# A change to a kernel

A Trainium2 kernel in raw Bass. Each change is traced through the code before it is run; then its result is given, and at the end why.

## The inputs

From the reference program:

~~~python
D_MODEL = 1024
BATCH = 1
SEQ = 512
DEPTH = 1
N_HEADS = 8
HEAD_DIM = 64
ATTN_WIDTH = N_HEADS * HEAD_DIM
IDX_HEADS = 4
IDX_DIM = 64
TOPK_MAX = 256
Q_BLOCK = 128
POOL_WINDOWS = (2, 4, 8, 16)
POOL_GROUPS = 4
POOL_GROUP_DIM = 128
POOL_WIDTH = POOL_GROUPS * POOL_GROUP_DIM
D_FF = 2816
CONV_WIDTH = 3
EPS = 1e-6
N_MOD = 6
IN_SIZES = (ATTN_WIDTH, ATTN_WIDTH, ATTN_WIDTH,
            IDX_HEADS * IDX_DIM, IDX_DIM, IDX_HEADS,
            POOL_WIDTH,
            D_MODEL, D_MODEL)
IN_TOTAL = sum(IN_SIZES)
kernel_name = "hybrid_dsa_pool_convffn_block"
_drawn_inputs = setup_inputs
def setup_inputs(seed: int = 0) -> dict:
    key = jax.random.key(seed)
    ks = jax.random.split(key, 20)
    f = jnp.float32
    D = D_MODEL
    nrm = lambda k, shape, fan: jax.random.normal(k, shape, f) * (fan ** -0.5)
    return {
        "x": jax.random.normal(ks[0], (BATCH, SEQ, D), f),
        "c": jax.random.normal(ks[1], (BATCH, D), f),
        "w_ada": nrm(ks[2], (DEPTH, D, N_MOD * D), D) * 0.5,
        "b_ada": jax.random.normal(ks[3], (DEPTH, N_MOD * D), f) * 0.02,
        "norm1_g": 1.0 + 0.05 * jax.random.normal(ks[4], (DEPTH, D), f),
        "w_in": nrm(ks[5], (DEPTH, D, IN_TOTAL), D),
        "q_norm_g": 1.0 + 0.05 * jax.random.normal(ks[6], (DEPTH, HEAD_DIM), f),
        "k_norm_g": 1.0 + 0.05 * jax.random.normal(ks[7], (DEPTH, HEAD_DIM), f),
        "w_attn_br": nrm(ks[8], (DEPTH, ATTN_WIDTH, D), ATTN_WIDTH),
        "w_pool_grp": nrm(ks[9], (DEPTH, POOL_GROUPS, POOL_GROUP_DIM, POOL_GROUP_DIM), POOL_GROUP_DIM),
        "pool_scale": 1.0 + 0.1 * jax.random.normal(ks[10], (DEPTH, POOL_WIDTH), f),
        "w_pool_br": nrm(ks[11], (DEPTH, POOL_WIDTH, D), POOL_WIDTH),
        "w_out": nrm(ks[12], (DEPTH, D, D), D),
        "norm2_g": 1.0 + 0.05 * jax.random.normal(ks[13], (DEPTH, D), f),
        "w_up": nrm(ks[14], (DEPTH, D, 2 * D_FF), D),
        "conv_w": nrm(ks[15], (DEPTH, CONV_WIDTH, 2 * D_FF), CONV_WIDTH),
        "conv_b": jax.random.normal(ks[16], (DEPTH, 2 * D_FF), f) * 0.02,
        "w_down": nrm(ks[17], (DEPTH, D_FF, D), D_FF),
    }
def setup_inputs(seed=0):
    import zlib
    import numpy as np
    out = dict(_drawn_inputs(seed))
    spreads = {}
    factors = {'norm1_g': 3.005,
     'q_norm_g': 8.0,
     'k_norm_g': 8.0,
     'pool_scale': 3.569,
     'norm2_g': 3.736,
     'conv_b': 8.0}
    for name, (base, spread) in spreads.items():
        noise = np.random.default_rng([zlib.crc32(name.encode()), seed]).standard_normal(out[name].shape)
        drawn = base * np.exp(spread * noise) if base else spread * noise
        out[name] = __import__('jax').numpy.asarray(drawn.astype(out[name].dtype))
    for name, factor in factors.items():
        out[name] = (out[name] * factor).astype(out[name].dtype)
    return out
~~~

## The kernel

This version passes the check below. Parts that the changes do not touch are left out, as marked.

~~~python
from contextlib import ExitStack
import concourse.bass as bass
from concourse import mybir
F32 = mybir.dt.float32
F32R = mybir.dt.float32r
ALU = mybir.AluOpType
ACT = mybir.ActivationFunctionType
AX_X = mybir.AxisListType.X
P = 128
S, D, FF = 512, 1024, 2816
H, HD = 8, 64
IH = 4
TOPK = 128
TAPS = 3
EPS = 1e-6
NT = S // P
KD = D // P
KA = H * HD // P
KF = FF // P
NPAIR = H // 2
WINDOWS = (2, 4, 8, 16)
PAD = 16
# ... lines 23 to 31 left out
NSTAGE = 3
# ... lines 33 to 39 left out
STEPS = NT * H
SLOTS = STEPS + 5
ORDER = (0, 3, 1, 2)
# ... lines 43 to 48 stand in the diff
    if t < STEPS:
        p, n = divmod(t // 2, 4)
        return ("gp" if n < 2 else "pb", 2 * p + n % 2), "low" if t % 2 else "high"
    return {STEPS: (("ga", 0), "high"), STEPS + 1: (("ga", 0), "low"),
            STEPS + 3: (("ga", 1), "high"), STEPS + 4: (("ga", 1), "low")}.get(t)
class Schedule:
    def __init__(self):
        self.items = []
        self.units = []
        self.unit = {}
# ... lines 59 to 79 left out
    def group(self, g):
        self.units.append((1, g))
        self.item_of.append(None)
        self.unit["mg", g] = len(self.units) - 1
        self.opens((("mg", g), "dve"))
    def pair(self, w, kind, m, c0, nk, drain):
        self.load(w, (c0 + m * P,), 0, nk, [(kind, m), (kind, m + 1)])
        self.opens(((kind, m), drain), ((kind, m + 1), drain))
def schedule():
    s = Schedule()
    s.pair("in", "qi", 0, C_QI, KD, "dve")
    s.load("in", (C_KI,), 0, KD, [("kw", 0)])
    s.opens((("kw", 0), "dve"))
    for kind, c0, drain in (("q", C_Q, "dve"), ("k", C_K, "act")):
# ... lines 94 to 101 stand in the diff
        if m % 2 == 0:
            s.items.append(("w", "in", ((C_U if kind == "u" else C_V) + m * P,), 0, KD))
            s.last_use.append(None)
            staged[kind] = len(s.items) - 1
        s.units.append((KD, m % 2))
        s.item_of.append(staged[kind])
        s.unit[kind, m] = len(s.units) - 1
        s.opens(((kind, m), "act"))
        if m % 2:
            s.last_use[staged[kind]] = ("unit", len(s.units))
# ... lines 112 to 127 left out
        for k0 in range(0, KF, KD):
# ... lines 129 to 133 left out
def build_layer(nc, x, c, w_ada, b_ada, norm1_g, w_in, q_norm_g, k_norm_g, w_attn_br, w_pool_grp, pool_scale,
                w_pool_br, w_out, norm2_g, w_up, conv_w, conv_b, w_down, out):
    sch = schedule()
# ... lines 137 to 151 left out
    with ExitStack() as ctx:
# ... lines 153 to 164 left out
        ident = place("ident", [P, P], F32)
# ... lines 166 to 170 left out
        qgain = place("qgain", [P, 1], F32)
# ... lines 172 to 177 left out
        wi = place("wi", [P, NT * IH], F32)
# ... lines 179 to 184 left out
        hT = place("hT", [P, 2, KD, S], F32R)
# ... lines 186 to 188 left out
        def arena(name, shape, dt, kb):
            return place(name, shape, dt, base + int(kb * K1))
# ... lines 191 to 197 left out
                      for j, n in enumerate((2 * q, 2 * q + 1))] for q in range(KD // 2)]
        qT = arena("qT", [P, 2, KA, S], F32R, 0)
        kT = arena("kT", [P, 2, KA, S], F32R, 16)
# ... lines 201 to 211 stand in the diff
        iscore = arena("iscore", [P, NPAIRS - P], F32, 93)
        work = arena("work", [P, NPAIRS - P], F32, 97.5)
# ... lines 214 to 225 stand in the diff
        araw = arena("araw", [P, S], F32, 101)
        macc = arena("macc", [P, D], F32, 103)
        nrm = arena("nrm", [P, 2, S], F32, 97)
# ... lines 229 to 237 left out
        banks = [ctx.enter_context(nc.psum_tensor(f"bank{n}", [P, S], F32)) for n in range(8)]
        SC, PT, OB = banks[3:5], banks[5:7], banks[7]
# ... lines 240 to 252 left out
        drained = {"act": sem("drained_act"), "dve": sem("drained_dve")}
# ... lines 254 to 285 left out
        part_hi = sem("part_hi")
        wi_t = sem("wi_t")
        wi_row = sem("wi_row")
        wi_ok = sem("wi_ok")
        i_dot = sem("i_dot")
        i_relu = sem("i_relu")
        i_sum = sem("i_sum")
# ... lines 293 to 298 left out
        pad_ok = sem("pad_ok")
# ... lines 300 to 328 left out
        class Progress:
            def __init__(self, eng, step):
                self.eng, self.step, self.n, self.last = eng, step, {}, None
            def did(self, ins, signal=None):
                signal = self.step if signal is None else signal
                self.n[id(signal)] = self.n.get(id(signal), 0) + 1
                ins.then_inc(signal, 1)
                self.last = (signal, self.n[id(signal)])
                return self.last
            def settle(self, mark=None):
                signal, n = mark or self.last
                self.eng.wait_ge(signal, n)
        def bank(name):
            return banks[sch.chunk[name] % NBANK]
        def await_chunk(eng, name):
            eng.wait_ge(used, sch.unit[name] + 1)
        def await_drained(eng, name):
            who, n = drained_count[sch.chunk[name]]
            eng.wait_ge(drained[who], n)
        def await_bank(eng, name):
            if sch.chunk[name] >= NBANK:
                who, n = drained_count[sch.chunk[name] - NBANK]
                eng.wait_ge(drained[who], n)
# ... lines 352 to 373 left out
        def _(sp):
            def load_item(n):
                item = sch.items[n]
                if n >= NSTAGE:
                    kind, count = sch.last_use[n - NSTAGE]
                    sp.wait_ge({"mod": mod_sum, "unit": low}[kind], count)
# ... lines 380 to 385 left out
                _, w, columns, k0, k1 = item
                if len(columns) == 2:
                    for part, c0 in enumerate(columns):
                        sp.dma_start(slot[:, part * WU:(part + 1) * WU].rearrange("p (k n) -> p k n", n=P),
                                     weights[w][:, k0:k1, c0:c0 + P]).then_inc(stage_in[n % NSTAGE], 16)
# ... lines 391 to 393 left out
                sp.dma_start(slot[:, 0:(k1 - k0) * wide].rearrange("p (k n) -> p k n", n=wide),
                             weights[w][:, k0:k1, c0:c0 + wide]).then_inc(stage_in[n % NSTAGE], 16)
# ... lines 396 to 406 left out
            for r, src in ((V_Q, q_norm_g), (V_K, k_norm_g)):
                for half in range(2):
                    sp.dma_start(rows[r:r + 1, 0, half * HD:(half + 1) * HD], src).then_inc(rows_in, 16)
# ... lines 410 to 415 left out
            sp.dma_start(wgrp[:, :, :], w_pool_grp[0].rearrange("g c d -> c g d")).then_inc(wgrp_in, 16)
# ... lines 417 to 428 left out
        def _(pool):
            pool.memset(ident[:, :], 0.0).then_inc(consts, 1)
            pool.memset(cap[:, :], -TAKEN_BELOW).then_inc(consts, 1)
# ... lines 432 to 435 left out
            pool.iota(invn[:, :], [[1, PAD]], base=1, channel_multiplier=0,
                      allow_small_or_imprecise_dtypes=True).then_inc(consts, 1)
            pool.wait_ge(consts, 6)
            pool.affine_select(out=ident[:, :], in_=ident[:, :], compare_op=ALU.not_equal, fill=1.0, base=0,
                               pattern=[[-1, P]], channel_multiplier=1).then_inc(consts, 1)
            pool.affine_select(out=cap[:, :], in_=cap[:, :], compare_op=ALU.is_ge, fill=FUTURE, base=0,
                               pattern=[[-1, P]], channel_multiplier=1).then_inc(consts, 1)
            pool.affine_select(out=halves[:, 0:1], in_=halves[:, 0:1], compare_op=ALU.is_gt, fill=0.0, base=HD,
                               pattern=[[0, 1]], channel_multiplier=-1).then_inc(consts, 1)
            pool.affine_select(out=halves[:, 1:2], in_=halves[:, 1:2], compare_op=ALU.is_ge, fill=0.0, base=-HD,
# ... lines 446 to 453 stand in the diff
                    n = summed[0]
                    pool.wait_ge(high, n + 1)
                    if n >= NRING:
                        pool.wait_ge(used, n - NRING + 1)
                    pool.tensor_tensor(unit_split(n, 1), unit_source(n), unit_split(n, 0).bitcast(F32),
                                       ALU.subtract).then_inc(low, 1)
                    summed[0] += 1
# ... lines 461 to 470 stand in the diff
                        pool.wait_ge(w_step, adds[0])
                    dst = wsum[0] if src is not wsum[0] else wsum[1]
                    last = 2 * have == WINDOWS[g]
                    ins = pool.tensor_tensor(dst[:, 2 * have - 1:], src[:, 2 * have - 1:],
                                             src[:, have - 1:PAD + S - have], ALU.add)
                    if last:
                        ins.then_inc(w_ok, 1)
                    else:
                        ins.then_inc(w_step, 1)
                        adds[0] += 1
                    src, have = dst, 2 * have
            def pooled_low(g):
                pool.wait_ge(p_hi, g + 1)
                pool.tensor_tensor(pooled[:, 1, :], pmean[:, :], pooled[:, 0, :].bitcast(F32),
                                   ALU.subtract).then_inc(p_lo, 1)
            def k_low(m):
                pool.wait_ge(k_hi, m + 1)
                pool.tensor_tensor(kT[:, 1, m, :], knorm[:, m % 2, :], kT[:, 0, m, :].bitcast(F32),
# ... lines 489 to 514 stand in the diff
            me = Progress(act, act_step)
            made = [0]
            def high_parts(upto):
                while made[0] < min(upto, len(sch.units)):
# ... lines 519 to 555 left out
            def h_high(which, shift):
                act.wait_ge(mod_ok, shift + (2 if shift == 0 else 1))
                for k in range(KD):
                    act.wait_ge(n_ok, which * KD + k + 1)
                    me.did(act.activation(hT[:, 0, k, :], nrm[:, k % 2, :], ACT.Identity,
                                          bias=mod[:, shift * KD + k:shift * KD + k + 1]), h_hi)
            h_high(0, 0)
            for m in range(2):
                chunk(("qi", m))
                me.did(act.activation(qiT[:, 0, m, :], bank(("qi", m))[:, :], ACT.Copy), part_hi)
            chunk(("kw", 0))
            b = bank(("kw", 0))
# ... lines 568 to 594 stand in the diff
                                      PT[m % 2][:, :].rearrange("p (t h d) -> p t h d", t=NT, h=2), ACT.Copy), v_hi)
            def v_raw(m):
                chunk(("v", m))
                if m >= 2:
                    act.wait_ge(v_t, m - 1)
                me.did(act.activation(vraw[:, m % 2, :], bank(("v", m))[:, :], ACT.Copy), drained["act"])
            def mixed(g):
                name = ("mg", g)
                chunk(name)
                me.did(act.activation(mix[:, 0, g, :], bank(name)[:, :], ACT.Copy,
                                      scale=vec[:, V_POOL + g:V_POOL + g + 1]), part_hi)
# ... lines 606 to 616 left out
            def u_raw(g):
                chunk(("u", g))
                if g >= 2:
                    act.wait_ge(p_ok, g - 1)
                me.did(act.activation(u[g % 2][:, PAD:PAD + S], bank(("u", g))[:, :], ACT.Copy), drained["act"])
            def pooled_high(g):
                act.wait_ge(p_ok, g + 1)
                if g:
                    act.wait_ge(used, sch.unit["mg", g - 1] + 1)
                me.did(act.activation(pooled[:, 0, :], pmean[:, :], ACT.Copy), p_hi)
            u_raw(0)
            act.wait_ge(qk_mean, 1)
# ... lines 629 to 659 stand in the diff
                if t == 0:
                    act.wait_ge(sel_ok, NT - 1)
                if t >= 2:
                    act.wait_ge(exp_ok, t - 1)
                me.did(act.activation(logit[:, t % 2, 0:n], dsel[:, offset(i):offset(i + 1)], ACT.Copy,
                                      scale=alibi[:, i * H + h:i * H + h + 1]), linear)
            alibi_terms(0)
            def gate(n):
# ... lines 668 to 670 left out
                me.did(act.activation(tga[:, n % 2, :], bank(("ga", n))[:, :], ACT.Tanh, scale=0.5), drained["act"])
            for t in range(SLOTS):
# ... lines 673 to 691 left out
                if 2 <= t < STEPS + 2:
                    n = (step_of(t - 2)[1] + 1) * P
                    act.wait_ge(prob_t, t - 1)
                    if t == 2:
                        act.wait_ge(k_lo, KA)
# ... lines 697 to 703 left out
                if t and filler(t - 1) and filler(t - 1)[1] == "low":
                    name = filler(t - 1)[0]
                    chunk(name)
                    if name[0] == "gp":
                        me.did(act.activation(ypool[:, name[1], :], bank(name)[:, :], ACT.Tanh, scale=0.5),
                               drained["act"])
# ... lines 710 to 722 left out
            for m in range(KD):
                chunk(("wo", m))
                await_drained(act, ("wo", m))
# ... lines 726 to 731 left out
            def last_tap(kind, m, y):
                col = m if kind == "ua" else KF + m
                chunk((kind, m))
                me.did(act.activation(y[:, m % 2, :], bank((kind, m))[:, :], ACT.Identity,
                                      bias=conv[:, TAPS * 2 * KF + col:TAPS * 2 * KF + col + 1],
                                      scale=conv[:, (TAPS - 1) * 2 * KF + col:(TAPS - 1) * 2 * KF + col + 1]), y_tap)
# ... lines 738 to 740 left out
            for m in range(KF):
# ... lines 742 to 747 left out
                await_drained(act, ("ua", m))
# ... lines 749 to 760 left out
        def _(dve):
# ... lines 762 to 845 left out
            def low_of(out_ap, full, hi, signal):
                me.did(dve.tensor_tensor(out_ap, full, hi.bitcast(F32), ALU.subtract), signal)
            for m in range(2):
                dve.wait_ge(part_hi, m + 1)
                low_of(qiT[:, 1, m, :], bank(("qi", m))[:, :], qiT[:, 0, m, :], drained["dve"])
            dve.wait_ge(part_hi, 4)
            b = bank(("kw", 0))
            me.did(dve.tensor_tensor(kiT[HD:P, 1, :], b[0:HD, :], kiT[0:HD, 0, :].bitcast(F32), ALU.subtract))
            low_of(kiT[0:HD, 1, :], b[0:HD, :], kiT[0:HD, 0, :], drained["dve"])
            dve.wait_ge(wi_t, 1)
# ... lines 856 to 876 stand in the diff
                    src = work if rounds[0] else iscore
                    me.settle()
                    found = [me.did(dve.max(top8[:, i, :], row_of(src, i))) for i in range(1, NT)]
                    for i in range(1, NT):
                        me.settle(found[i - 1])
# ... lines 882 to 897 stand in the diff
                dve.wait_ge(v_hi, m + 1)
                low_of(vS[:, :, 2 * m:2 * m + 2, 1, :], PT[m % 2][:, :].rearrange("p (t h d) -> p t h d", t=NT, h=2),
                       vS[:, :, 2 * m:2 * m + 2, 0, :], v_lo)
            def mixed(g):
                dve.wait_ge(part_hi, 4 + KA + g + 1)
                me.did(dve.scalar_tensor_tensor(out=mix[:, 1, g, :], in0=bank(("mg", g))[:, :],
                                                scalar=vec[:, V_POOL + g:V_POOL + g + 1], in1=mix[:, 0, g, :].bitcast(F32),
                                                op0=ALU.mult, op1=ALU.subtract), drained["dve"])
            def pool_mean(g):
                window = WINDOWS[g]
                src, own = wsum[g % 2], u[g % 2]
                dve.wait_ge(w_ok, g + 1)
                if g:
                    dve.wait_ge(p_lo, g)
                me.did(dve.scalar_tensor_tensor(out=pmean[:, window - 1:], in0=src[:, PAD + window - 1:],
                                                scalar=1.0 / window, in1=own[:, PAD + window - 1:],
                                                op0=ALU.mult, op1=ALU.subtract))
                me.did(dve.tensor_tensor(pmean[:, 0:window - 1], src[:, PAD:PAD + window - 1], invn[:, 0:window - 1],
                                         ALU.mult))
                me.settle()
                me.did(dve.tensor_tensor(pmean[:, 0:window - 1], pmean[:, 0:window - 1], own[:, PAD:PAD + window - 1],
                                         ALU.subtract), p_ok)
            def k_normed(m):
                dve.wait_ge(kroot_t, m + 1)
                if m >= 2:
                    dve.wait_ge(k_lo, m - 1)
                me.did(dve.scalar_tensor_tensor(out=knorm[:, m % 2, :], in0=kraw[:, m, :], scalar=vec[:, V_K:V_K + 1],
                                                in1=SC[m % 2][:, :], op0=ALU.mult, op1=ALU.mult), kn_ok)
            top_rounds(1)
            dve.wait_ge(qk_root, 1)
            me.did(dve.reciprocal(stat[:, 2, :], stat[:, 1, :]), qk_inv)
            for h in range(H):
                me.did(dve.tensor_scalar(alibi[:, :].rearrange("p (t h) -> p h t", h=H)[:, h, :],
                                         stat[:, 1, :].rearrange("p (t h) -> p h t", h=2 * H)[:, h, :],
# ... lines 932 to 948 stand in the diff
                me.did(dve.tensor_scalar(dsel[:, offset(i):offset(i + 1)], row_of(work, i), TAKEN_BELOW, BIG,
                                         ALU.is_gt, ALU.mult))
            me.settle()
# ... lines 952 to 961 stand in the diff
                if t >= 7 and t % NT == 3:
                    h = t // NT - 1
                    dve.wait_ge(head_lo, h + 1)
                    r = (h % 2) * HD
                    me.did(dve.tensor_tensor(araw[r:r + HD, :], OB[0:HD, :], araw[r:r + HD, :], ALU.add), head_ok)
                if t < STEPS:
# ... lines 968 to 971 left out
                    me.did(dve.tensor_tensor_reduce(logit[:, t % 2, 0:n], logit[:, t % 2, 0:n], SC[t % 2][:, 0:n],
# ... lines 973 to 992 left out
                if t and filler(t - 1) and filler(t - 1)[1] == "low" and filler(t - 1)[0][0] == "pb":
# ... lines 994 to 996 left out
                    dve.wait_ge(drained["act"], drained_count[sch.chunk["gp", m]][1])
                    me.did(dve.scalar_tensor_tensor(out=ypool[:, m, :], in0=ypool[:, m, :], scalar=1.0,
                                                    in1=bank(name)[:, :], op0=ALU.add, op1=ALU.mult),
                           drained["dve"])
# ... lines 1001 to 1009 left out
            for m in range(KD):
# ... lines 1011 to 1013 left out
                dve.wait_ge(drained["act"], drained_count[sch.chunk["ga", m]][1])
                if m >= 2:
                    dve.wait_ge(m_lo, m - 1)
                me.did(dve.scalar_tensor_tensor(out=msum[:, m % 2, :], in0=tga[:, m % 2, :], scalar=1.0,
                                                in1=bank(("ab", m))[:, :], op0=ALU.add, op1=ALU.mult), drained["dve"])
# ... lines 1019 to 1024 left out
            for m in range(KD):
# ... lines 1026 to 1028 left out
                me.did(dve.scalar_tensor_tensor(out=xT[:, m, :], in0=bank(("wo", m))[:, :],
                                                scalar=mod[:, 2 * KD + m:2 * KD + m + 1], in1=xT[:, m, :],
                                                op0=ALU.mult, op1=ALU.add), drained["dve"])
# ... lines 1032 to 1038 left out
            def first_taps(kind, m, y):
                col = m if kind == "ua" else KF + m
                dve.wait_ge(y_tap, 2 * m + (1 if kind == "ua" else 2))
                for back in (1, 2):
# ... lines 1043 to 1045 left out
                    me.did(dve.scalar_tensor_tensor(out=y[:, m % 2, back:], in0=bank((kind, m))[:, 0:S - back],
                                                    scalar=w, in1=y[:, m % 2, back:], op0=ALU.mult, op1=ALU.add),
                           drained["dve"] if back == 2 else None)
# ... lines 1049 to 1051 left out
            for m in range(KF):
# ... lines 1053 to 1057 left out
                me.settle()
                me.did(dve.tensor_tensor(ya[:, m % 2, :], ya[:, m % 2, :], yb[:, m % 2, :], ALU.mult), g_ok)
            gu_low(KF - 1)
            for m in range(KD):
                await_chunk(dve, ("dn", m))
                me.did(dve.scalar_tensor_tensor(out=xT[:, m, :], in0=bank(("dn", m))[:, :],
                                                scalar=mod[:, 5 * KD + m:5 * KD + m + 1], in1=xT[:, m, :],
# ... lines 1065 to 1074 stand in the diff
            def low_products(n, out_bank, rhs, k0=0, last=True):
                nk = sch.units[n][0]
                lo = unit_split(n, 1)
                pe.wait_ge(low, n + 1)
                for k in range(nk):
                    mm = pe.matmul(out_bank[:, :], lo[:, k, :], rhs[:, 0, k0 + k, :], start=False,
                                   stop=last and k == nk - 1)
                mm.then_inc(used, 1)
            def product(name, rhs):
                await_bank(pe, name)
                high_products(sch.unit[name], bank(name), rhs)
                low_products(sch.unit[name], bank(name), rhs)
            def first_products(names, which):
                for name in names:
                    await_bank(pe, name)
                    pe.wait_ge(high, sch.unit[name] + 1)
                    pe.wait_ge(low, sch.unit[name] + 1)
                for k in range(KD):
# ... lines 1093 to 1098 left out
                    for name in names:
                        mm = pe.matmul(bank(name)[:, :], unit_split(sch.unit[name], 0)[:, k, :], hT[:, 1, k, :],
                                       start=False, stop=k == KD - 1)
                        if k == KD - 1:
                            mm.then_inc(used, 1)
            pe.wait_ge(consts, 11)
            pe.wait_ge(c_in, 16)
            pe.transpose(banks[2][:, 0:KD], crow[:, :], ident[0:KD, 0:KD]).then_inc(c_t, 1)
            pe.wait_ge(x_in, 16 * NT)
            for k in range(KD):
                if k >= 4:
                    pe.wait_ge(x_kept[k % 2], (k - 4) // 2 + 1)
                for t in range(NT):
                    mm = pe.transpose((SC + PT)[k % 4][:, t * P:(t + 1) * P], xn[:, t, k * P:(k + 1) * P],
                                      ident[:, :])
                mm.then_inc(x_t, 1)
            def spread_roots(which):
                pe.wait_ge(diag_ok, NT * (which + 1))
                for t in range(NT):
                    mm = pe.matmul(SC[0][:, t * P:(t + 1) * P], ones[:, :], diag[:, t, :], start=True, stop=True)
                mm.then_inc(root_b, 1)
            def mod_columns(j):
# ... lines 1121 to 1125 left out
                for k in range(KD):
                    mm = pe.matmul((SC[0] if j == 2 else OB)[:, MC + k:MC + k + 1], macc[:, k * P:(k + 1) * P], ones[:, 0:1],
                                   start=True, stop=True)
                mm.then_inc(mod_col, 1)
# ... lines 1130 to 1134 left out
            pe.transpose(OB[:, 2 * P:2 * P + left], rows[0:left, 2, :], ident[0:left, 0:left]).then_inc(rows_t, 1)
            spread_roots(0)
            pe.wait_ge(c_silu, 1)
            for q in range(KD // 2):
                pe.wait_ge(ada_in[q][0], 16)
                for r in range(2):
                    k = 2 * q + r
                    for half in range(2):
                        mm = pe.matmul(banks[half][0:1, :], csil[:, k:k + 1],
                                       ada_first[q][0][:, r, half * S:(half + 1) * S],
                                       start=k == 0, stop=k == KD - 1)
            mm.then_inc(mod_first, 1)
            pe.wait_ge(mod_row, 2)
            for k in range(KD):
                mm = pe.matmul(banks[2][:, k:k + 1], mrow[:, k * P:(k + 1) * P], ones[0:1, 0:1], start=True, stop=True)
            mm.then_inc(mod_turn, 1)
            mod_columns(1)
# ... lines 1152 to 1175 stand in the diff
                    pe.wait_ge(wi_ok, 1)
                for t in range(NT):
                    mm = pe.matmul(OB[:, t * 2 * H + 2 * n:t * 2 * H + 2 * n + 2], sq[:, n % 2, t * P:(t + 1) * P],
# ... lines 1179 to 1189 stand in the diff
                    pe.wait_ge(v_lo, m - 1)
                for t in range(NT):
                    mm = pe.transpose(PT[m % 2][:, t * P:(t + 1) * P], vraw[:, m % 2, t * P:(t + 1) * P], ident[:, :])
                mm.then_inc(v_t, 1)
            def k_turn(m):
                pe.wait_ge(kroot_ok, m + 1)
                if m >= 2:
                    pe.wait_ge(kn_ok, m - 1)
                for t in range(NT):
                    mm = pe.transpose(SC[m % 2][:, t * P:(t + 1) * P], kroot[:, m % 2, t * P:(t + 1) * P], ident[:, :])
                mm.then_inc(kroot_t, 1)
            def group(g):
                pe.wait_ge(p_lo, g + 1)
                product(("mg", g), pooled[:, :, :].rearrange("p a (k n) -> p a k n", k=1))
            product(("u", 0), hT)
# ... lines 1205 to 1227 stand in the diff
                    r = slice((h % 2) * HD, (h % 2 + 1) * HD)
                    if t % (2 * NT) == 0:
                        pe.wait_ge(k_lo, h // 2 + 1)
                    if t < 2:
                        pe.wait_ge(kn_ok, KA)
# ... lines 1233 to 1237 left out
                    for a, b in THREE:
                        mm = pe.matmul(SC[t % 2][:, 0:(i + 1) * P], qT[r, a, h // 2, i * P:(i + 1) * P],
                                       kT[r, b, h // 2, 0:(i + 1) * P], start=(a, b) == (0, 0), stop=a == 1)
                    mm.then_inc(score, 1)
                if 2 <= t < STEPS + 2:
# ... lines 1243 to 1246 left out
                    for j in range(i + 1):
                        mm = pe.transpose(PT[t % 2][:, j * P:(j + 1) * P], prob[:, t % 2, j * P:(j + 1) * P],
                                          ident[:, :])
                    mm.then_inc(prob_t, 1)
                if filler(t):
                    name, part = filler(t)
                    if part == "high":
                        await_bank(pe, name)
                    (high_products if part == "high" else low_products)(
                        sch.unit[name], bank(name), mix if name[0] == "pb" else hT)
                if 3 <= t < STEPS + 3:
# ... lines 1258 to 1261 left out
                    for j in range(i + 1):
                        for part in range(2):
                            mm = pe.matmul(OB[:, i * P:(i + 1) * P], vS[:, j, h, :, :],
                                           pT[:, (t - 1) % 2, part, j * P:(j + 1) * P],
                                           start=j == 0 and part == 0, stop=j == i and part == 1)
                    mm.then_inc(pv_ok, 1)
# ... lines 1268 to 1277 left out
            def token_squares(m):
# ... lines 1279 to 1281 left out
                for t in range(NT):
                    mm = pe.matmul(OB[:, m * NT + t:m * NT + t + 1], sq2[:, m % 2, t * P:(t + 1) * P], ones[:, 0:1],
                                   start=True, stop=True)
                mm.then_inc(x2_sum, 1)
# ... lines 1286 to 1301 left out
            def out_turn(m):
                pe.wait_ge(drained["dve"], drained_count[sch.chunk["dn", m]][1])
                if m >= 2:
                    pe.wait_ge(out_ok, m - 1)
                for t in range(NT):
                    mm = pe.transpose(PT[m % 2][:, t * P:(t + 1) * P], xT[:, m, t * P:(t + 1) * P], ident[:, :])
                mm.then_inc(out_t, 1)
            for m in range(0, KD, 2):
                n = sch.unit["dn", m] - 4
                for k0 in range(0, KF, KD):
                    pe.wait_ge(gu_lo, min(k0 + KD, KF))
                    for half in range(2):
                        if k0 == 0:
                            await_bank(pe, ("dn", m + half))
# ... lines 1316 to 1344 left out
~~~

## The check

Each version is built for the chip and then run in the instruction-level simulator with its race detector on. The run must end, and the outputs must be finite and agree with the reference within bounds. A version can fail by a data race, a semaphore race, a deadlock, NaN or inf, wrong values, a read of memory that it has not written, or a refusal by the build. The simulator fills memory that was never written with NaN and refuses most reads of bytes that still belong to an earlier tile.

## Change 1, to the kernel above

~~~diff
--- before.py
+++ after.py
@@ -43,6 +43,8 @@
 MC, WC = 480, NT * 2 * H
 MOD2_SLOT = STEPS // 2 + 2
 ROW_LOADS = 11
+def index_steps(n):
+    return range(3 * (n - 1), 3 * n) if 1 <= n <= (NT - 1) * IH // 3 else ()
 def step_of(t):
     return t // NT, ORDER[t % NT]
 def filler(t):
@@ -94,8 +96,8 @@
         for m in range(0, KA, 2):
             s.pair("in", kind, m, c0, KD, drain)
     staged = {}
-    for kind, m in (("u", 0), ("u", 1), ("u", 2), ("mg", 0), ("u", 3), ("mg", 1), ("v", 0), ("mg", 2), ("v", 1),
-                    ("mg", 3), ("v", 2), ("v", 3)):
+    for kind, m in (("u", 0), ("u", 1), ("u", 2), ("u", 3), ("v", 0), ("mg", 0), ("v", 1), ("mg", 1), ("v", 2),
+                    ("mg", 2), ("v", 3), ("mg", 3)):
         if kind == "mg":
             s.group(m)
             continue
@@ -201,11 +203,11 @@
         vS = arena("vS", [P, NT, H, 2, HD], F32R, 32)
         kraw = arena("kraw", [P, KA, S], F32, 48)
         sq = arena("sq", [P, 2, S], F32, 56)
-        dist = arena("dist", [P, S], F32, 60)
-        wgrp = arena("wgrp", [P, KA, P], F32, 62)
+        dist = arena("dist", [P, S], F32, 76)
+        wgrp = arena("wgrp", [P, KA, P], F32, 78)
         qiT = arena("qiT", [P, 2, 2, S], F32R, 64)
         kiT = arena("kiT", [P, 2, S], F32R, 72)
-        vraw = arena("vraw", [P, 2, S], F32, 28)
+        vraw = arena("vraw", [P, 2, S], F32, 93)
         wiT = arena("wiT", [P, S], F32, 84)
         cap = arena("cap", [P, P], F32, 86.5)
         dsel = arena("dsel", [P, NPAIRS], F32, 88)
@@ -214,12 +216,12 @@
         relu = arena("relu", [P, 2, S], F32, 102)
         kroot = arena("kroot", [P, 2, S], F32, 80)
         knorm = arena("knorm", [P, 2, S], F32, 84)
-        u = [arena(f"u{n}", [P, PAD + S], F32, 16 + 2.0625 * n) for n in range(2)]
-        wsum = [arena(f"wsum{n}", [P, PAD + S], F32, 20.125 + 2.0625 * n) for n in range(2)]
-        pmean = arena("pmean", [P, S], F32, 24.25)
+        u = [arena(f"u{n}", [P, PAD + S], F32, 64 + 2.0625 * n) for n in range(2)]
+        wsum = [arena(f"wsum{n}", [P, PAD + S], F32, 68.125 + 2.0625 * n) for n in range(2)]
+        pmean = arena("pmean", [P, S], F32, 72.25)
         pooled = arena("pooled", [P, 2, S], F32R, 103)
-        mix = arena("mix", [P, 2, KA, S], F32R, 64)
-        ypool = arena("ypool", [P, KD, S], F32, 48)
+        mix = arena("mix", [P, 2, KA, S], F32R, 48)
+        ypool = arena("ypool", [P, KD, S], F32, 64)
         pT = arena("pT", [P, 2, 2, S], F32R, 80)
         logit = arena("logit", [P, 2, S], F32, 93)
         prob = arena("prob", [P, 2, S], F32, 97)
@@ -446,8 +448,6 @@
                                pattern=[[0, 1]], channel_multiplier=1).then_inc(consts, 1)
             pool.affine_select(out=dsel[:, 0:P], in_=dist[:, (NT - 1) * P:S], compare_op=ALU.is_ge, fill=BIG, base=0,
                                pattern=[[-1, P]], channel_multiplier=1).then_inc(consts, 1)
-            pool.memset(u[0][:, 0:PAD], 0.0).then_inc(pad_ok, 1)
-            pool.memset(u[1][:, 0:PAD], 0.0).then_inc(pad_ok, 1)
             summed = [0]
             def low_parts(upto):
                 while summed[0] < upto:
@@ -461,10 +461,11 @@
             adds = [0]
             def window_sums(g):
                 pool.wait_ge(drained["act"], drained_count[sch.chunk["u", g]][1])
-                if g == 0:
-                    pool.wait_ge(pad_ok, 2)
-                else:
+                if g:
                     pool.wait_ge(p_ok, g)
+                if g < 2:
+                    pool.memset(u[g][:, 0:PAD], 0.0).then_inc(pad_ok, 1)
+                    pool.wait_ge(pad_ok, g + 1)
                 src, have = u[g % 2], 1
                 while have < WINDOWS[g]:
                     if have > 1:
@@ -489,26 +490,26 @@
                                    ALU.subtract).then_inc(k_lo, 1)
             def through(name):
                 low_parts(sch.unit[name] + 1)
-            through(("mg", 0))
+            through(("u", 2))
             window_sums(0)
             through(("u", 3))
+            pooled_low(0)
             window_sums(1)
-            pooled_low(0)
-            through(("mg", 1))
+            through(("v", 0))
+            k_low(0)
             window_sums(2)
-            through(("v", 0))
-            pooled_low(1)
-            through(("mg", 2))
-            window_sums(3)
-            through(("v", 1))
-            pooled_low(2)
-            through(("v", 2))
-            pooled_low(3)
-            through(("gp", 1))
-            k_low(0)
             k_low(1)
+            through(("mg", 0))
             k_low(2)
             k_low(3)
+            through(("mg", 1))
+            pooled_low(1)
+            through(("v", 2))
+            window_sums(3)
+            through(("mg", 2))
+            pooled_low(2)
+            through(("mg", 3))
+            pooled_low(3)
             low_parts(len(sch.units))
         @block.scalar
         def _(act):
@@ -568,27 +569,28 @@
             me.did(act.activation(wiT[0:IH, :], b[HD:HD + IH, :], ACT.Copy), wi_row)
             me.did(act.activation(kiT[0:HD, 0, :], b[0:HD, :], ACT.Copy), part_hi)
             me.did(act.activation(kiT[HD:P, 0, :], b[0:HD, :], ACT.Copy), part_hi)
-            def indexer(i):
-                for h in range(IH):
-                    n = (i - 1) * IH + h
-                    act.wait_ge(i_dot, n + 1)
-                    if n >= 2:
-                        act.wait_ge(i_sum, n - 1)
-                    me.did(act.activation(relu[:, n % 2, 0:(i + 1) * P], SC[n % 2][:, 0:(i + 1) * P], ACT.Relu,
-                                          scale=HD ** -0.5), i_relu)
+            def index_relu(n):
+                i = n // IH + 1
+                act.wait_ge(i_dot, n + 1)
+                if n >= 2:
+                    act.wait_ge(i_sum, n - 1)
+                me.did(act.activation(relu[:, n % 2, 0:(i + 1) * P], SC[n % 2][:, 0:(i + 1) * P], ACT.Relu,
+                                      scale=HD ** -0.5), i_relu)
             for n in range(2 * KA):
                 kind, m = ("q", n) if n < KA else ("k", n - KA)
                 name = (kind, m)
+                for k in index_steps(n)[:2]:
+                    index_relu(k)
                 chunk(name)
                 if n >= 2:
                     act.wait_ge(sq_used, n - 1)
                 me.did(act.activation(sq[:, n % 2, :], bank(name)[:, :], ACT.Square), sq_ok)
                 if kind == "q":
                     me.did(act.activation(qT[:, 0, m, :], bank(name)[:, :], ACT.Copy, scale=qgain[:, 0:1]), part_hi)
-                    for i in {0: (1, 2), 1: (3,)}.get(m, ()):
-                        indexer(i)
                 else:
                     me.did(act.activation(kraw[:, m, :], bank(name)[:, :], ACT.Copy), drained["act"])
+                for k in index_steps(n)[2:]:
+                    index_relu(k)
             def v_high(m):
                 act.wait_ge(v_t, m + 1)
                 me.did(act.activation(vS[:, :, 2 * m:2 * m + 2, 0, :],
@@ -629,31 +631,22 @@
             me.did(act.activation(stat[:, 1, :], stat[:, 0, :], ACT.Sqrt), qk_root)
             u_raw(1)
             pooled_high(0)
-            u_raw(2)
-            mixed(0)
-            pooled_high(1)
-            u_raw(3)
-            mixed(1)
-            pooled_high(2)
-            v_raw(0)
-            mixed(2)
-            pooled_high(3)
-            v_raw(1)
-            v_high(0)
-            mixed(3)
             k_spread(0)
             k_spread(1)
-            v_raw(2)
-            v_high(1)
+            u_raw(2)
             k_high(0)
             k_spread(2)
-            v_raw(3)
-            v_high(2)
             k_high(1)
             k_spread(3)
-            v_high(3)
+            u_raw(3)
             k_high(2)
             k_high(3)
+            for g in range(KA):
+                v_raw(g)
+                mixed(g)
+                if g < KA - 1:
+                    pooled_high(g + 1)
+                v_high(g)
             def alibi_terms(t):
                 h, i = step_of(t)
                 n = (i + 1) * P
@@ -856,21 +849,21 @@
             me.did(dve.tensor_scalar(wi[:, :], OB[:, WC:WC + NT * IH], IH ** -0.5, None, ALU.mult), wi_ok)
             def row_of(tensor, i):
                 return tensor[:, offset(i) - P:offset(i + 1) - P]
-            def indexer(i):
+            def index_sum(n):
+                i, h = n // IH + 1, n % IH
                 acc = row_of(iscore, i)
-                for h in range(IH):
-                    n = (i - 1) * IH + h
-                    dve.wait_ge(i_relu, n + 1)
+                dve.wait_ge(i_relu, n + 1)
+                me.settle()
+                w = wi[:, i * IH + h:i * IH + h + 1]
+                r = relu[:, n % 2, 0:(i + 1) * P]
+                if h == 0:
+                    me.did(dve.tensor_scalar(acc, r, w, None, ALU.mult), i_sum)
+                else:
+                    me.did(dve.scalar_tensor_tensor(out=acc, in0=r, scalar=w, in1=acc, op0=ALU.mult, op1=ALU.add),
+                           i_sum)
+                if h == IH - 1:
                     me.settle()
-                    w = wi[:, i * IH + h:i * IH + h + 1]
-                    r = relu[:, n % 2, 0:(i + 1) * P]
-                    if h == 0:
-                        me.did(dve.tensor_scalar(acc, r, w, None, ALU.mult), i_sum)
-                    else:
-                        me.did(dve.scalar_tensor_tensor(out=acc, in0=r, scalar=w, in1=acc, op0=ALU.mult, op1=ALU.add),
-                               i_sum)
-                me.settle()
-                me.did(dve.tensor_tensor(acc[:, i * P:], acc[:, i * P:], cap[:, :], ALU.min))
+                    me.did(dve.tensor_tensor(acc[:, i * P:], acc[:, i * P:], cap[:, :], ALU.min))
             rounds = [0]
             def top_rounds(n):
                 for _ in range(n):
@@ -882,16 +875,17 @@
                         me.did(dve.match_replace(out=row_of(work, i), in_to_replace=top8[:, i, :],
                                                  in_values=row_of(src, i), imm_value=TAKEN))
                     rounds[0] += 1
-            for m in range(KA):
-                dve.wait_ge(part_hi, 4 + m + 1)
-                me.did(dve.scalar_tensor_tensor(out=qT[:, 1, m, :], in0=bank(("q", m))[:, :], scalar=qgain[:, 0:1],
-                                                in1=qT[:, 0, m, :].bitcast(F32), op0=ALU.mult, op1=ALU.subtract),
-                       drained["dve"])
-                for i in {0: (1, 2), 1: (3,)}.get(m, ()):
-                    indexer(i)
-                if m >= 2:
-                    top_rounds(1)
-            top_rounds(7)
+            for n in range(2 * KA):
+                for k in index_steps(n)[:2]:
+                    index_sum(k)
+                if n < KA:
+                    dve.wait_ge(part_hi, 4 + n + 1)
+                    me.did(dve.scalar_tensor_tensor(out=qT[:, 1, n, :], in0=bank(("q", n))[:, :], scalar=qgain[:, 0:1],
+                                                    in1=qT[:, 0, n, :].bitcast(F32), op0=ALU.mult, op1=ALU.subtract),
+                           drained["dve"])
+                for k in index_steps(n)[2:]:
+                    index_sum(k)
+            top_rounds(6)
             dve.wait_ge(sq_used, 2 * KA)
             me.did(dve.tensor_scalar(stat[:, 0, :], OB[:, 0:NT * 2 * H], 1.0 / HD, EPS, ALU.mult, ALU.add), qk_mean)
             def v_low(m):
@@ -932,17 +926,18 @@
                                          -slope(h), None, ALU.mult))
             pool_mean(0)
             top_rounds(1)
+            k_normed(0)
+            k_normed(1)
             pool_mean(1)
-            mixed(0)
             top_rounds(1)
-            pool_mean(2)
-            mixed(1)
-            top_rounds(1)
-            pool_mean(3)
-            mixed(2)
-            top_rounds(1)
-            v_low(0)
-            mixed(3)
+            k_normed(2)
+            k_normed(3)
+            top_rounds(2)
+            for g in range(2):
+                mixed(g)
+                pool_mean(g + 2)
+                v_low(g)
+                top_rounds(2)
             top_rounds(TOPK // 8 - rounds[0])
             me.settle()
             for i in range(1, NT):
@@ -952,10 +947,10 @@
             for i in range(1, NT):
                 me.did(dve.tensor_tensor(dsel[:, offset(i):offset(i + 1)], dsel[:, offset(i):offset(i + 1)],
                                          dist[:, (NT - 1 - i) * P:S], ALU.add), sel_ok)
-            for m in range(1, KA):
-                v_low(m)
-                k_normed(m - 1)
-            k_normed(KA - 1)
+            mixed(2)
+            v_low(2)
+            mixed(3)
+            v_low(3)
             for t in range(SLOTS):
                 if t == MOD2_SLOT:
                     mod_vector(2)
@@ -1065,10 +1060,10 @@
                                                 op0=ALU.mult, op1=ALU.add), drained["dve"])
         @block.tensor
         def _(pe):
-            def high_products(n, out_bank, rhs, k0=0, first=True):
+            def high_products(n, out_bank, rhs, k0=0, first=True, ks=None):
                 hi = unit_split(n, 0)
                 pe.wait_ge(high, n + 1)
-                for k in range(sch.units[n][0]):
+                for k in ks or range(sch.units[n][0]):
                     for part in range(2):
                         pe.matmul(out_bank[:, :], hi[:, k, :], rhs[:, part, k0 + k, :],
                                   start=first and k == 0 and part == 0, stop=False)
@@ -1152,24 +1147,24 @@
             pe.wait_ge(mod_ok, 2)
             first_products((("qi", 0), ("qi", 1)), 0)
             product(("kw", 0), hT)
-            pe.wait_ge(wi_row, 1)
-            for t in range(NT):
-                mm = pe.transpose(OB[:, WC + t * IH:WC + (t + 1) * IH], wiT[0:IH, t * P:(t + 1) * P],
-                                  ident[0:IH, 0:IH])
-            mm.then_inc(wi_t, 1)
+            def wi_turn():
+                pe.wait_ge(wi_row, 1)
+                for t in range(NT):
+                    mm = pe.transpose(OB[:, WC + t * IH:WC + (t + 1) * IH], wiT[0:IH, t * P:(t + 1) * P],
+                                      ident[0:IH, 0:IH])
+                mm.then_inc(wi_t, 1)
             THREE = ((0, 0), (0, 1), (1, 0))
-            def indexer(i):
-                for h in range(IH):
-                    n = (i - 1) * IH + h
-                    if n == 0:
-                        await_drained(pe, ("kw", 0))
-                    if n >= 2:
-                        pe.wait_ge(i_relu, n - 1)
-                    r = slice((h % 2) * HD, (h % 2 + 1) * HD)
-                    for a, b in THREE:
-                        mm = pe.matmul(SC[n % 2][:, 0:(i + 1) * P], qiT[r, a, h // 2, i * P:(i + 1) * P],
-                                       kiT[r, b, 0:(i + 1) * P], start=(a, b) == (0, 0), stop=a == 1)
-                    mm.then_inc(i_dot, 1)
+            def index_dot(n):
+                i, h = n // IH + 1, n % IH
+                if n == 0:
+                    await_drained(pe, ("kw", 0))
+                if n >= 2:
+                    pe.wait_ge(i_relu, n - 1)
+                r = slice((h % 2) * HD, (h % 2 + 1) * HD)
+                for a, b in THREE:
+                    mm = pe.matmul(SC[n % 2][:, 0:(i + 1) * P], qiT[r, a, h // 2, i * P:(i + 1) * P],
+                                   kiT[r, b, 0:(i + 1) * P], start=(a, b) == (0, 0), stop=a == 1)
+                mm.then_inc(i_dot, 1)
             def squares(n):
                 pe.wait_ge(sq_ok, n + 1)
                 if n == 0:
@@ -1179,11 +1174,22 @@
                                    halves[:, :], start=True, stop=True)
                 mm.then_inc(sq_used, 1)
             for n in range(2 * KA):
-                product(("q", n) if n < KA else ("k", n - KA), hT)
-                if n:
+                name = ("q", n) if n < KA else ("k", n - KA)
+                if index_steps(n):
+                    await_bank(pe, name)
+                    first, second, third = index_steps(n)
+                    high_products(sch.unit[name], bank(name), hT, ks=range(KD // 2))
+                    index_dot(first)
+                    high_products(sch.unit[name], bank(name), hT, ks=range(KD // 2, KD))
+                    index_dot(second)
+                    low_products(sch.unit[name], bank(name), hT)
+                    index_dot(third)
+                else:
+                    product(name, hT)
+                if n == 0:
+                    wi_turn()
+                else:
                     squares(n - 1)
-                for i in {0: (1, 2), 1: (3,)}.get(n, ()):
-                    indexer(i)
             def v_turn(m):
                 pe.wait_ge(drained["act"], drained_count[sch.chunk["v", m]][1])
                 if m >= 2:
@@ -1205,23 +1211,17 @@
             squares(2 * KA - 1)
             product(("u", 1), hT)
             product(("u", 2), hT)
-            group(0)
+            k_turn(0)
+            k_turn(1)
             product(("u", 3), hT)
-            group(1)
+            k_turn(2)
             product(("v", 0), hT)
-            group(2)
-            product(("v", 1), hT)
-            v_turn(0)
-            group(3)
-            product(("v", 2), hT)
-            v_turn(1)
-            k_turn(0)
-            product(("v", 3), hT)
-            v_turn(2)
-            k_turn(1)
-            v_turn(3)
-            k_turn(2)
             k_turn(3)
+            for g in range(KA):
+                group(g)
+                if g < KA - 1:
+                    product(("v", g + 1), hT)
+                v_turn(g)
             for t in range(SLOTS):
                 if t < STEPS:
                     h, i = step_of(t)
~~~

### Trace

1. Hunks in order.
 - `index_steps(n)` is new: three indexer numbers for each n = 1..4.
 - Schedule order becomes u0 u1 u2 u3 v0 mg0 v1 mg1 v2 mg2 v3 mg3.
 - Arena: `dist` 60→76, `wgrp` 62→78, `vraw` 28→93, `u` 16→64, `wsum` 20.125→68.125, `pmean` 24.25→72.25, `mix` 64→48, `ypool` 48→64.
 - Pool: pad memsets of `u` move into `window_sums`; the low-part, window and `k_low` sequence is reordered.
 - ACT: `index_relu` is spread over the q/k loop; the u, k, v, mg sequence is reordered.
 - DVE: `index_sum` is spread; top rounds, `k_normed`, `mixed` and `v_low` are reordered.
 - PE: `high_products` gains `ks`; `wi_turn` moves after q0; `index_dot` falls between pieces of a product; `k_turn`, `group` and `v_turn` are reordered.

2. Index numbering. (NT-1)*IH//3 = 4, so n=1 gives 0,1,2; n=2 gives 3,4,5; n=3 gives 6,7,8; n=4 gives 9,10,11. All twelve occur once, in order, on PE, ACT and DVE. `ks=range(4)` then `range(4, 8)` issue start only at k=0, part 0. A range is truthy, so `ks or` keeps it. Of the two halves of a product, only `low_products` raises `used`, once per unit. The indexer banks are SC (3, 4), the product banks lie below 3 given `SC = banks[3:5]` and the rotation, so the inserted starts clear no bits of the open group.

3. Does the interleave lock at n=1? PE: high half of q1, dot 0, high half, dot 1, low half, dot 2 (needs `i_relu` 1). ACT: relu 0 and 1, then `chunk(q1)`, sq, qT, then relu 2 (`i_dot` 3, `i_sum` 1). DVE: sums 0, 1, then qT low, then sum 2. ACT meets relu 0 before `chunk(q1)`, so the high part of q1 must already exist. `chunk` is left out. The unchanged version bounds it: Pool ran `through(("mg", 0))` before `window_sums(0)`, while ACT sat at `pooled_high(0)` after `chunk(u1)`; mg0 was two units past u1. So `chunk` makes at least two units ahead, and q1 is ready from q0. The trip closes. At n=2, dot 3 needs `i_relu` 2, relu 4 needs `i_sum` 3, which DVE gave at the end of n=1. At n=4 (k0) DVE has no drain; sums 9, 10, 11 follow each other.

4. `wi_turn` after q0: DVE blocks at `wi_t` before its q loop. q0 needs only the bank of qi0, drained by DVE earlier, so PE reaches `wi_turn`. `squares(0)` still waits `wi_ok` before writing OB, after DVE's OB read.

5. `index_sum` settles on its last DVE instruction, which can be the qT operation rather than the previous sum. That one is issued after the sum, and the Trainium skill gives VectorE a strict FIFO queue, so its completion covers the sum. The cap minimum still follows a settle on the h=3 sum.

6. New u area. 64 to 74.25 KiB lies over `qiT` (64–72) and `kiT` (72–76). ACT's `u_raw(0)` follows relu 11, which waited `i_dot` 12, so all PE reads are finished. Pool's memset of `u[0][:, 0:PAD]` follows `drained["act"]` for u0; `pad_ok` is awaited at 1, then 2. For g=2, 3 `u_raw` writes only from PAD, so the zero pads remain. `pmean` (72.25–74.25) is written by DVE after relu 11 was consumed. `wsum` follows Pool's same wait.

7. `mix` at 48–64 lies over `kraw` (48–56) and `sq` (56–60). Is kraw still needed? ACT's `mixed(0)` follows `k_high(3)`; k_high is left out, but `kT` high parts need `knorm`, so kn_ok is its only source. DVE's own low writes at 56–60 follow its `sq_used` wait of 8. The area 60–64 was vacated by dist and wgrp.

8. `vraw` (93–97) over `iscore` (93–97.5). Only round 0 reads iscore; later rounds and dsel read `work`. ACT's `v_raw(0)` follows `p_ok` waits, and `pool_mean(0)` follows seven rounds on DVE. logit shares 93–97, but `alibi_terms(0)` follows `v_high(3)`, which waits `v_t` 4. Closed.

9. `kT` (16–32) no longer shares with u or vraw, so `k_high(0)` before `u_raw(3)` is harmless. `knorm` over wiT and cap: both were consumed before, on `wi_t` and on DVE itself. k_turn(0) rewrites SC[0] after `kroot_ok`, an ACT signal later than relu 10.

10. Middle deadlock test. ACT: u_raw(2), k_high(0), k_spread(2), k_high(1), k_spread(3), u_raw(3), k_high(2). These need kn_ok 2 and kroot_t 2, from k_turn 0 and 1 right after u2. `u_raw(3)` needs p_ok 2: pool_mean(1) needs w_ok 2 and p_lo 1, and Pool reaches both after `through(u3)`, whose high part came with chunk(u1) at the latest. `k_high(2)` needs k_normed(2), which needs k_lo 1; Pool's k_low(0) follows `through(v0)`. High of v0 is made by chunk(u2) at the latest, with at least two units ahead. k_normed(3) needs k_lo 2: window_sums(2) has u2 and p_ok 2. k_turn(3) follows v0. No cycle.

11. Tail. g=0: group(0) has p_lo 1; mg0's bank is u2's, drained. v1 needs Pool after k_low(3), reached. pooled_low(1) needs p_hi 2, and ACT gives it after `used` of mg0. pool_mean(2) needs p_lo 2, window_sums(3) needs p_ok 3, pooled_low(2) needs p_hi 3, pool_mean(3) needs p_lo 3. v2's bank needs DVE mixed(0), v3's needs mixed(1); v_turn(2) needs v_lo 1, v_turn(3) v_lo 2. All precede on DVE. Drain order per engine (ACT u0..u3, v0..v3; DVE mg0..3) equals schedule order. Rounds: 6+1+1+1+2+2+2 = 15, plus 1 makes 16.

12. `ypool` at 64–80 over dist (76–78) and wgrp (78–80). Its first writes come inside the slots, after ACT waited `sel_ok` 3 and after the mg units. pmean and u were consumed before p_lo 4.

13. What occupied 76–80 early, and what later sits in 64–80? Lines 191–197 and 229–237 are left out, so early tenants (xn, ada_first) and late ones (tga, msum) cannot be placed. No printed line shows a clash.

14. Weighing: no printed line fails. The riskiest access is ACT's u_raw over qiT, closed by relu 11's `i_dot` wait; the Pool chain through v0 is closed by the lookahead. The residual risk is the unseen arena tenants, which would show as a race. The forecast is a pass.

Verdict before the run: it passes the check (chance of passing: 77 in 100).

### Result

The version passed the check.

## Why change 1 passed

A near version failed with a data race:

~~~text
RaceCondition: Single-core race (core 0)
WRITE(ada3_1_84) without proper synchronization with prior op WRITE(u0_103) which is Pool instruction #17, but this WRITE is only synchronized with Pool instructions through #4. The current op is SDMA packets on HWDGE queue of SP (qSPDynamicHW) engines 0,1,2,3,4,5,6,7,8,9,10,11,12,13,14,15 (#24 on engine 0).
Prior Instruction I-371 :  PL Memset out=[dt.float32@u0_103_set:[[528, 128], [1, 16]]] mode=Const constant=0  update:S[pad_ok]++1
[cut]
~~~

From that version to this one:

~~~diff
--- before.py
+++ after.py
@@ -449,6 +449,4 @@
             pool.affine_select(out=dsel[:, 0:P], in_=dist[:, (NT - 1) * P:S], compare_op=ALU.is_ge, fill=BIG, base=0,
                                pattern=[[-1, P]], channel_multiplier=1).then_inc(consts, 1)
-            pool.memset(u[0][:, 0:PAD], 0.0).then_inc(pad_ok, 1)
-            pool.memset(u[1][:, 0:PAD], 0.0).then_inc(pad_ok, 1)
             summed = [0]
             def low_parts(upto):
@@ -464,8 +462,9 @@
             def window_sums(g):
                 pool.wait_ge(drained["act"], drained_count[sch.chunk["u", g]][1])
-                if g == 0:
-                    pool.wait_ge(pad_ok, 2)
-                else:
+                if g:
                     pool.wait_ge(p_ok, g)
+                if g < 2:
+                    pool.memset(u[g][:, 0:PAD], 0.0).then_inc(pad_ok, 1)
+                    pool.wait_ge(pad_ok, g + 1)
                 src, have = u[g % 2], 1
                 while have < WINDOWS[g]:
@@ -504,7 +503,8 @@
             k_low(2)
             k_low(3)
-            window_sums(3)
             through(("mg", 1))
             pooled_low(1)
+            through(("v", 2))
+            window_sums(3)
             through(("mg", 2))
             pooled_low(2)
~~~

The new `u` area starts at 64 KiB, and the near version's message names `ada3_1_84`, a load by SP's queue that lands on the same bytes as `u0`. Any early write to `u` is therefore the weak place. The moved memset in `window_sums` stands behind `pool.wait_ge(drained["act"], drained_count[sch.chunk["u", g]][1])`. For g=0 that count comes from ACT's `u_raw(0)`, after PE's product of u0. That product follows `pe.wait_ge(mod_ok, 2)` and all index dots. The dots end the `qiT`/`kiT` reads. The printed `mod_first` matmuls read only `ada_first[q][0]`, and the reader of `ada3_1` is left out, so that the `mod_ok` wait comes after this load and its reader is inferred; the pass agrees with it. `pool.wait_ge(pad_ok, g + 1)` then orders the zeros before the sums.

The near version still had `pool.memset(u[0][:, 0:PAD], 0.0).then_inc(pad_ok, 1)` among the constants, with no wait for the tenant of those bytes. Its message names that memset, Pool instruction #17, raising `pad_ok`, and says the load's write is synchronized with Pool only through #4. Its write pattern, 16 elements in rows of 528, is the pad. The rule comes from the message: two writes of the same bytes need an order. The diff's last hunk mends something that the message does not report: `window_sums(3)` waits for `p_ok` 3, which `pool_mean(2)` raises only after `p_lo` 2, and the near version's Pool gave that later, in `pooled_low(1)`. The address of `ada3_1` is left out, so the overlap rests on the message. That `ada3_1` is one of the `ada_first` slots is likely, from the names.

On a chip. No chip run of this version is shown, and a pass in the simulator leaves that open.

The trace in hindsight. The forecast was right. Step 6 decided it: "Pool's memset of `u[0][:, 0:PAD]` follows `drained["act"]` for u0" is the guard whose lack raced in the near version. It used that guard against `qiT` and `kiT` only; the early load that actually raced was left open in step 13, and step 14 ranked `u_raw` over `qiT` as riskiest. Recounted: twelve index numbers, 16 rounds and `pmean` ending at 74.25 agree with the code; banks three chunks apart (steps 2 and 11) fit `SC = banks[3:5]`, but the value of `NBANK` is left out. Steps 3 and 10 rest on left-out `chunk`, bounded by the earlier order; step 7 on left-out `k_high`, step 9 on left-out `kroot_ok`, step 13 on left-out arena lines. The result settles the open doubt of 13 for the simulator.

To carry over. When a buffer moves to arena bytes that hold an early load, check its set-up writes too, such as a pad memset issued with the constants: each needs a wait that comes after the load and its readers.
